# A change to a kernel

A Trainium2 kernel in raw Bass. Each change is traced through the code before it is run; then its result is given, and at the end why.

## The inputs

From the reference program:

~~~python
D_MODEL = 1024
BATCH = 1
SEQ = 256
DEPTH = 2
N_MIXERS = 2
N_RET_LAYERS = (DEPTH + 1) // 2
N_MLA_LAYERS = DEPTH // 2
DN_ALPHA = (2.0 * DEPTH) ** 0.25
DN_BETA = (8.0 * DEPTH) ** -0.25
LN_EPS = 1e-5
ROPE_BASE = 10000.0
RET_HEADS = 4
RET_DK = D_MODEL // RET_HEADS
RET_DV = 2 * RET_DK
RET_HK = RET_HEADS * RET_DK
RET_HV = RET_HEADS * RET_DV
RET_IN = 2 * RET_HK + 2 * RET_HV
RET_CHUNK = 128
MLA_HEADS = 8
MLA_NOPE = 128
MLA_ROPE = 64
MLA_VDIM = 128
MLA_Q_RANK = 384
MLA_KV_RANK = 256
MLA_IN = MLA_Q_RANK + MLA_KV_RANK + MLA_ROPE
MLA_QBLOCK = 128
PEER_HEADS = 8
PEER_NKEYS = 128
PEER_EXPERTS = PEER_NKEYS * PEER_NKEYS
PEER_DKEY = 256
PEER_HALF = PEER_DKEY // 2
PEER_TOPK = 16
PEER_TOKEN_BLOCK = 128
DEPTH_2 = 1
CHUNK = 64
QBLK = 128
MEM_LEN = 256
EPS = 1e-6
POOL_WIDTH = D_MODEL // 4
POOL_GROUPS = 4
POOL_GDIM = POOL_WIDTH // POOL_GROUPS
POOL_WINDOWS = (2, 4, 8, 16)
RWKV_WIDTH = D_MODEL // 4
RWKV_HEAD = 64
RWKV_HEADS = RWKV_WIDTH // RWKV_HEAD
def setup_inputs(seed=0):
    out = dict(first_inputs(seed))
    for name, value in second_inputs(seed + 1).items():
        if name != "x":
            out[name + "_2"] = value
    return out
def setup_inputs(seed=0):
    import zlib
    import numpy as np
    out = dict(_drawn_inputs(seed))
    spreads = {}
    factors = {'ret_gn_g': 8.0,
     'ret_gn_b': 7.889,
     'mla_q_norm': 8.0,
     'mla_kv_norm': 8.0,
     'mix_norm_g_2': 2.836,
     'pool_scale_2': 7.436,
     'rwkv_w2_2': 7.55,
     'rwkv_a0_2': 5.796,
     'rwkv_k_k_2': 6.921,
     'rwkv_k_a_2': 4.163,
     'rwkv_ln_w_2': 8.0,
     'rwkv_ln_b_2': 8.0,
     'diff_q_norm_2': 6.175,
     'diff_k_norm_2': 6.185,
     'diff_lk1_2': 4.37,
     'diff_lk2_2': 4.976,
     'diff_subln_2': 5.862,
     'xa_norm_g_2': 8.0,
     'mem_norm_g_2': 8.0,
     'xa_q_norm_2': 8.0,
     'xa_k_norm_2': 8.0,
     'ffn_norm_g_2': 12.47,
     'ffn_conv_b_2': 17.614}
    for name, (base, spread) in spreads.items():
        noise = np.random.default_rng([zlib.crc32(name.encode()), seed]).standard_normal(out[name].shape)
        drawn = base * np.exp(spread * noise) if base else spread * noise
        out[name] = __import__('jax').numpy.asarray(drawn.astype(out[name].dtype))
    for name, factor in factors.items():
        out[name] = (out[name] * factor).astype(out[name].dtype)
    return out
~~~

## The kernel

This version passes the check below. Parts that the changes do not touch are left out, as marked.

~~~python
from contextlib import ExitStack
import numpy as np
import concourse.bass as bass
from concourse import mybir
F32 = mybir.dt.float32
F32R = mybir.dt.float32r
I32 = mybir.dt.int32
U32 = mybir.dt.uint32
BF16 = mybir.dt.bfloat16
ALU = mybir.AluOpType
ACT = mybir.ActivationFunctionType
AX = mybir.AxisListType.X
P = 128
T = 256
TB = T // P
D = 1024
KD = D // P
BANK = 512
# ... lines 19 to 22 left out
ALPHA = 4.0 ** 0.25
# ... lines 24 to 30 left out
MLA_SCALE = float((NOPE + ROPE) ** -0.5)
PH, NK, TOPK = 8, 128, 16
# ... lines 33 to 62 left out
BY_ACT = ("ret_in0", "ret_in1", "ret_in2", "ret_in3", "ret_in4", "ret_in5", "ret_out",
# ... lines 64 to 66 left out
          "xa_wk_2", "xa_wq_2", "xa_wv_2", "xa_wo_2", "up0", "up1", "up2", "up3", "up4", "up5", "down")
# ... lines 68 to 78 left out
            "G1B", "U0", "ex3", "pT", "osq", "ort", "yrt", "mem0", "rT", "mem1"]
POOL_TOLD = ["pairs", "blank", "Qblank", "aoff1", "aoff2", "aoff3", "aoff4", "aoff5", "AB"]
NORMS = ("ln_mix_g", "ln_mix_b", "ln_ffn_g", "ln_ffn_b", "mix_norm_g_2", "xa_norm_g_2", "ffn_norm_g_2", "mem_norm_g_2")
# ... lines 82 to 87 stand in the diff
    return [(name, layer, k * P, P, ((c0, cols),)) for k in range(k_tiles)]
def weight_plan(phases):
    plan = []
    for phase in phases:
# ... lines 92 to 95 left out
        if phase.startswith("peer"):
# ... lines 97 to 99 left out
            plan.append((phase + "_u", [("u_turned", l, n, P, ((0, 1024),)) for n in range(NK)]))
            plan.append((phase + "_v", [("peer_v", l, n, P, ((0, 1024),)) for n in range(NK)]))
# ... lines 102 to 146 left out
    before = np.tile(np.concatenate([s < t, s <= t], 1).astype(np.float32), (2, 1))
# ... lines 148 to 153 left out
def columns(x):
    def cols(v, p):
# ... lines 156 to 182 left out
    def next(self):
        return self.mark(self.step)
    def mark(self, sem, by=1):
        n = self.counts.setdefault(id(sem), Count())
        self.last = (sem, n.up(by))
        return sem, by
# ... lines 189 to 193 left out
        self.served = served
# ... lines 195 to 213 left out
        self.base, self.at, self.end = base, start, start + size
# ... lines 215 to 226 left out
def build(nc, x, out, phases=PHASES):
    ctx = ExitStack()
    with ctx:
# ... lines 230 to 243 left out
        stats = lasting.take(4, 2, 6)
        mv = lasting.take(2, 2)
        var8 = lasting.take(8, 2)
        rstd = lasting.take(16)
# ... lines 248 to 284 left out
        def ps(b0, n, parts=P):
            return psum[0:parts, b0:b0 + n, :].rearrange("p a b -> p (a b)")
        ring_loaded = [sem(f"ring_loaded{n}") for n in range(RING)]
        chunks_done = sem("chunks_done")
        psum_for_vec, psum_for_act = sem("psum_for_vec"), sem("psum_for_act")
        vec_served, act_served = sem("vec_served"), sem("act_served")
        vec_for_act, act_for_vec = sem("vec_for_act"), sem("act_for_vec")
# ... lines 292 to 306 left out
        stored, out_ready = sem("stored"), sem("out_ready")
# ... lines 308 to 311 left out
        begin, end, n_chunks = {}, {}, 0
        for key, chunks in plan:
# ... lines 314 to 319 left out
        for key, chunks in plan:
# ... lines 321 to 337 left out
        def everywhere(ap, parts=P):
# ... lines 339 to 510 left out
        def _(sync):
# ... lines 512 to 518 left out
            def load(n, k, src):
                if n >= RING:
                    sync.wait_ge(*split_done(n - RING))
                cols = src.shape[-1] * (src.shape[1] if len(src.shape) == 3 else 1)
# ... lines 523 to 543 left out
            def mixer_params():
                sync.wait_ge(weights_ready, 2 * NK)
# ... lines 546 to 551 left out
            for key, chunks in plan:
                phase = key[:5]
                for i, (name, l, r0, k, runs) in enumerate(chunks):
                    if key.endswith("_v") and phase in experts_before:
                        if i < STORE_LAG:
                            keep_hidden(phase, NK - STORE_LAG + i)
                        fetch_hidden(phase, i)
                        src = x["peer_v"][l].rearrange("(i j) d -> i j d", j=NK)[i]
# ... lines 560 to 568 left out
                        sync.wait_ge(*pe_told.of("kT"))
                        sync.dma_start(A["mixers"]["mem"], x["mem_2"][0].rearrange("(b p) d -> p b d", p=P)).then_inc(mem_loaded, 16)
                    if key.endswith("_q1") and i == 3:
# ... lines 572 to 581 stand in the diff
            norms_at += len(norms.get(phase, []))
            loads[phase], norm_loads[phase] = 16 * at, 16 * norms_at
        @block.gpsimd
        def _(gp):
            own = Last(pool_step)
            def done():
                gp.wait_ge(*own.last)
            def pool_mixers(a):
# ... lines 590 to 593 left out
                gp.wait_ge(weights_ready, 2 * NK)
# ... lines 595 to 629 left out
            for phase in phases:
                if phase == "mla":
                    pool_mla(A[phase])
                if phase.startswith("peer"):
                    for n in range(begin[phase + "_u"], begin[phase + "_u"] + BY_POOL):
# ... lines 635 to 640 left out
        def _(pe):
            banks = Banks({"v": vec_served, "a": act_served})
            to_pe, act_to_pe = Count(), Count()
            def hold(bs):
                for who, served in banks.served.items():
                    owed = [banks.of[b][1] for b in bs if b in banks.of and banks.of[b][0] is served]
                    if owed:
                        pe.wait_ge(served, max(owed))
            def arrived(n):
                pe.wait_ge(*split_done(n))
            def parts(n):
                return ring_hi[:, n % SPLIT, :], ring_lo[:, n % SPLIT, :]
            def passes(o, a, b, first, last):
                for i, (p, q) in enumerate(((0, 0), (0, 1), (1, 0))):
                    mm = pe.matmul(o, a[p], b[q], start=(first and i == 0),
                                   stop=(last and i == 2), skip_group_check=True)
                return mm
# ... lines 658 to 670 stand in the diff
                        pe.wait_ge(vec_for_pe, to_pe.up())
                    if streamed and k % 2 == 0:
# ... lines 673 to 683 stand in the diff
                        for tb in range(TB):
                            for c in range(0, tiles, BANK):
                                todo.append((ps(b0 + 2 * tb + c // BANK, 1)[:, 0:min(BANK, tiles - c)],
                                             [v[:, tb * P:(tb + 1) * P] for v in act_],
                                             [v[:, c:min(c + BANK, tiles)] for v in w], True))
                    else:
                        for i in range(tiles):
                            todo.append((ps(b0 + i // 2, 1)[:, (i % 2) * T:(i % 2) * T + T],
                                         [v[:, i * P:(i + 1) * P] for v in w], act_, i % 2 == 0))
                    for i, (o, a, b, first) in enumerate(todo):
                        mm = passes(o, a, b, k == 0 and first, k == kk - 1)
# ... lines 695 to 702 stand in the diff
                for k in range(n_k):
                    for tb in range(TB):
                        mm = pe.transpose(ps(b0 + k // per, 1, k_rows)[:, (k % per) * T + tb * P:(k % per) * T + (tb + 1) * P],
                                          src(k, tb), ident)
                    if k == n_k // 2 - 1:
                        mm.then_inc(psum_for_vec, 1)
                mm.then_inc(psum_for_act if who == "va" else psum_for_vec, 1)
# ... lines 710 to 713 left out
            def stream_T(src, first=False, scaled=False, who="a"):
                hold(range(4))
                for tb in range(TB):
# ... lines 717 to 720 left out
                    for k in range(KD):
# ... lines 722 to 727 left out
                        if tb == TB - 1 and k % 2:
                            mm.then_inc(psum_for_act if who == "a" else psum_for_vec, 1)
# ... lines 730 to 735 left out
            def pe_retention(a):
# ... lines 737 to 756 left out
                mm.then_inc(psum_for_vec, 1)
                decayed = banks.lend(range(4, 8), "v")
                def heads(tb):
# ... lines 760 to 764 left out
                    mm.then_inc(psum_for_vec, 1)
# ... lines 766 to 791 left out
            def pe_peer(phase, a):
# ... lines 793 to 812 left out
                def hidden(i):
# ... lines 814 to 824 left out
                    mm.then_inc(chunks_done, 1)
                def turn_routes():
# ... lines 827 to 832 left out
                    mm.then_inc(psum_for_vec, 1)
# ... lines 834 to 847 left out
                for i in range(NK):
                    hidden(i)
                    if i == TURN_AFTER:
# ... lines 851 to 866 stand in the diff
                                           start=(i == 0 and w == 0), stop=(i == NK - 1 and w == 2), skip_group_check=True)
                    return mm
# ... lines 869 to 879 stand in the diff
            def pe_mla(a):
                hold(range(4, 8))
                panel("mla_in", hk, "tokens", 4, MLA_IN, streamed=True)
# ... lines 883 to 891 left out
                mm.then_inc(psum_for_vec, 1)
                pe.wait_ge(*banks.lend(range(3), "v"))
                toks = []
                for n in range(2):
                    b0 = 4 * (1 - n)
                    hold(range(b0, b0 + 3))
                    for k in range(3):
                        c = begin[f"mla_uq{n}"] + k
                        arrived(c)
                        w = [v[:, 0:768].rearrange("p (h e) -> p h e", h=4) for v in parts(c)]
# ... lines 902 to 909 left out
                        mm.then_inc(chunks_done, 1)
                    toks += [banks.lend([b0, b0 + 1], "a"), banks.lend([b0 + 2], "v")]
                for n in range(2):
                    b0 = 4 * (1 - n)
                    hold(range(b0, b0 + 4))
                    for k in range(2):
# ... lines 916 to 926 left out
                        mm.then_inc(chunks_done, 1)
# ... lines 928 to 938 left out
                for n in range(2):
                    hold(range(4 * n, 4 * n + 4))
                    for tb in range(TB):
# ... lines 942 to 948 left out
                        mm.then_inc(psum_for_vec, 1)
# ... lines 950 to 953 left out
                for n in range(2):
# ... lines 955 to 961 left out
                    mm.then_inc(psum_for_vec, 1)
# ... lines 963 to 1181 left out
            def pe_cross(a):
# ... lines 1183 to 1205 left out
                for tb in range(TB):
# ... lines 1207 to 1211 left out
                    mm.then_inc(psum_for_vec, 1)
# ... lines 1213 to 1220 left out
                mm.then_inc(psum_for_vec, 1)
# ... lines 1222 to 1269 left out
        def _(vec):
            own = Last(vec_step)
            psum_v, from_act = Count(), Count()
            def done():
                vec.wait_ge(*own.last)
# ... lines 1275 to 1281 left out
            def split_to(end_):
                while n_split.n < min(end_, n_chunks):
                    n = n_split.n
                    if n in pool_count:
                        n_split.up()
                        continue
                    k, wide = chunk_size[n]
                    if n in tile_count:
                        vec.wait_ge(tile_hi, tile_count[n])
                        lower(n % RING, n % SPLIT, split_count[n], k, wide)
                    else:
                        vec.wait_ge(ring_loaded[n % RING], 16 * (n // RING + 1))
                        if n >= SPLIT:
                            vec.wait_ge(chunks_done, n - SPLIT + 1)
                        round_to(ring_hi[0:k, n % SPLIT, 0:wide], ring[0:k, n % RING, 0:wide]).then_inc(chunk_hi, 1)
                        vec.wait_ge(chunk_hi, hi_count[n])
                        lower(n % RING, n % SPLIT, split_count[n], k, wide)
                    n_split.up()
            def more(k, key):
                split_to(min(n_split.n + k, end[key] + SPLIT))
            def panel_done(key):
                split_to(end[key] + SPLIT)
                vec.wait_ge(chunks_done, end[key])
            def moments(src, tb):
                for c in range(2):
                    vec.bn_stats(stats[:, 2 * tb + c, 0, :], src[:, tb, c * BANK:(c + 1) * BANK]).then_inc(*own.next())
                done()
                vec.bn_aggr(mv[:, tb, :], stats[:, 2 * tb:2 * tb + 2, 0, :]).then_inc(*own.next())
                done()
            def inverse_root(tb):
                r = rstd[:, tb:tb + 1]
# ... lines 1313 to 1315 left out
            def add_block(key, b0, tb, scale, mark):
                if tb == 0:
                    from_psum()
                else:
                    vec.wait_ge(chunks_done, end[key])
                if scale is None:
                    i = vec.tensor_tensor(h[:, tb, :], h[:, tb, :], ps(b0 + 2 * tb, 2), ALU.add)
# ... lines 1323 to 1338 stand in the diff
                inverse_root(1)
                yield 1
            def ln_stream(key, b0, phase, after):
                norm = A[phase]["norm"]
                for tb in ln_moments(key, b0):
                    vec.tensor_scalar(h[:, tb, :], h[:, tb, :], mv[:, tb, 0:1], rstd[:, tb:tb + 1],
                                      ALU.subtract, ALU.mult).then_inc(*own.mark(vec_for_pe))
                split_to(end[key] + 2)
                take_lows(FIRST_KEY[after])
                vec.wait_ge(norm_loaded, norm_loads[phase])
                for i, op in enumerate((ALU.mult, ALU.add)):
# ... lines 1350 to 1354 left out
            def ln_whole(key, b0, phase, after):
                norm = A[phase]["norm"]
                vec.memset(rstd[:, 15:16], RMS_EPS).then_inc(*own.next())
                vec.wait_ge(norm_loaded, norm_loads[phase])
                for tb in ln_moments(key, b0, between=lambda: turn_scale(0)):
                    vec.scalar_tensor_tensor(h[:, tb, :], h[:, tb, :], mv[:, tb, 0:1], norm[:, 0, :],
                                             ALU.subtract, ALU.mult).then_inc(*own.next())
                    done()
                    vec.scalar_tensor_tensor(h[:, tb, :], h[:, tb, :], rstd[:, tb:tb + 1], norm[:, 1, :],
                                             ALU.mult, ALU.add).then_inc(*own.mark(vec_for_act))
                    done()
                    if tb:
                        vec.tensor_copy(misc[:, 511:512], iota[:, 0:1]).then_inc(*own.mark(phase_done))
                        split_to(end[key] + 2)
                        turn_scale(1)
                take_lows(FIRST_KEY[after])
            def turn_scale(tb):
                r = rstd[:, 8 + tb:9 + tb]
                vec.wait_ge(act_for_vec, from_act.up())
                vec.reciprocal(r, r).then_inc(*own.next())
                done()
                vec.tensor_scalar(diag[:, tb, :], ident, r, None, ALU.mult).then_inc(*own.mark(vec_for_pe))
# ... lines 1377 to 1391 stand in the diff
                    vec.wait_ge(act_for_vec, from_act.up())
                    part = slice(2 * i, 2 * i + 2)
                    vec.tensor_tensor(hT[:, 1, part, :], turned_[:, part, :], hT[:, 0, part, :].bitcast(F32), ALU.subtract).then_inc(
# ... lines 1395 to 1397 left out
            def take_columns(ahead, g=None, b=None):
                for i in range(KD // 2):
                    from_psum()
                    for k in range(2 * i, 2 * i + 2):
                        src = ps(i, 1)[:, (k % 2) * T:(k % 2 + 1) * T]
                        if g is None:
                            op = vec.tensor_copy(full[:, k % 2, :], src)
                        elif b is None:
# ... lines 1406 to 1408 left out
                        op.then_inc(*(served() if k % 2 else own.next()))
# ... lines 1410 to 1417 left out
            def take_turned(dst, b0):
                vec.wait_ge(psum_for_vec, psum_v.up())
# ... lines 1420 to 1427 left out
            def feed(key, src, first=0):
                for k in range(first, end[key] - begin[key], 4):
                    if k >= KD:
                        split_to(begin[key] + k - 4 + SPLIT)
                        vec.wait_ge(chunks_done, begin[key] + k - 4)
# ... lines 1433 to 1438 left out
            def take_matrix(dst, b0=0):
                for i in range(2):
                    vec.wait_ge(psum_for_vec, psum_v.up())
                    take_split(dst[:, 0, 4 * i:4 * i + 4, :], dst[:, 1, 4 * i:4 * i + 4, :], b0 + 2 * i, 2)
            def reduced(dst, ang, turn, quarter):
                vec.tensor_scalar(turn, ang, 1.0 / (2 * np.pi), 0.25 if quarter else 0.0, ALU.mult, ALU.add).then_inc(*own.next())
# ... lines 1445 to 1458 left out
            def vec_retention(a, phase):
# ... lines 1460 to 1467 left out
                vec.tensor_copy(a["turn"], a["ang"]).then_inc(*own.mark(vec_for_act))
# ... lines 1469 to 1510 left out
                def normed(tb):
                    from_psum()
                    for hd in range(RET_HEADS):
                        vec.bn_stats(stats[:, hd, 0, :], ps(4 + hd, 1)).then_inc(*own.next())
                    done()
                    for hd in range(RET_HEADS):
                        vec.bn_aggr(var8[:, 4 * tb + hd, :], stats[:, hd, 0, :]).then_inc(*own.next())
                    done()
                    r = rstd[:, 4 * tb:4 * tb + 4]
                    vec.tensor_scalar(r, var8[:, 4 * tb:4 * tb + 4, 1], LN_EPS, None, ALU.add).then_inc(*own.mark(vec_for_act))
# ... lines 1521 to 1533 left out
                def gated(half, ahead):
                    cols = slice(1024 * half, 1024 * (half + 1))
                    vec.wait_ge(*silu_done[half])
                    for tb in range(TB):
                        y = a["y"][:, tb, cols]
                        vec.tensor_tensor(y, y, a["g"][:, tb, cols], ALU.mult).then_inc(*(own.mark(vec_for_pe) if tb else own.next()))
# ... lines 1540 to 1555 left out
                split_to(begin["ret_out"] + 6)
                turned(hT, 0)
                ln_stream("ret_out", 4, phase, "peer0")
            def rms_stream(src, dst, gain, loaded):
                for tb in range(TB):
                    for c in range(2):
                        vec.bn_stats(stats[:, 2 * tb + c, 0, :], src[:, tb, c * BANK:(c + 1) * BANK]).then_inc(*own.next())
                done()
                for tb in range(TB):
                    vec.bn_aggr(mv[:, tb, :], stats[:, 2 * tb:2 * tb + 2, 0, :]).then_inc(*own.next())
                done()
                r = rstd[:, 0:TB]
                vec.tensor_tensor(r, mv[:, :, 0], mv[:, :, 0], ALU.mult).then_inc(*own.next())
                done()
                vec.scalar_tensor_tensor(r, r, RMS_EPS, mv[:, :, 1], ALU.add, ALU.add).then_inc(*own.mark(vec_for_act))
# ... lines 1571 to 1575 left out
                done()
                for tb in range(TB):
                    vec.tensor_scalar(dst[:, tb, :], dst[:, tb, :], rstd[:, tb:tb + 1], None, ALU.mult).then_inc(
                        *(own.mark(vec_for_pe) if tb == TB - 1 else own.next()))
# ... lines 1580 to 1589 stand in the diff
                    vec.tensor_copy(misc[:, 511:512], iota[:, 0:1]).then_inc(*own.mark(phase_done))
                    done()
            def softmax(src, p, top, total, last):
# ... lines 1593 to 1595 left out
                vec.tensor_tensor(rows_, src, bcast(top, 2, T), ALU.subtract).then_inc(*own.mark(vec_for_act))
# ... lines 1597 to 1603 left out
            def served():
                return own.mark(vec_served)
            def from_psum():
                vec.wait_ge(psum_for_vec, psum_v.up())
            def rooted(v, scale, eps):
                vec.tensor_scalar(v, v, scale, eps, ALU.mult, ALU.add).then_inc(*own.mark(vec_for_act))
# ... lines 1610 to 1613 left out
            def vec_mla(a, phase):
                half = ROPE // 2
                split_to(end["mla_in"] + 2)
                vec.wait_ge(chunks_done, end["mla_in"])
# ... lines 1618 to 1620 left out
                vec.tensor_scalar(r[:, 2:4], r[:, 2:4], 1.0 / KV_RANK, LN_EPS, ALU.mult, ALU.add).then_inc(*own.mark(vec_for_act))
# ... lines 1622 to 1654 left out
                for i in range(2):
                    b0 = 4 * (1 - i)
                    panel_done(f"mla_ukv{i}")
                    vec.tensor_copy(a["v"][:, :, i * BANK:(i + 1) * BANK],
                                    ps(b0 + 2, 2).rearrange("p (b c) -> p b c", b=TB)).then_inc(*served())
                def tops(n, tb):
# ... lines 1661 to 1664 left out
                    vec.tensor_scalar(top, top, -MLA_SCALE, None, ALU.mult).then_inc(*own.mark(vec_for_act))
# ... lines 1666 to 1688 left out
            def vec_mixers(a):
                cols, zm, z = a["cols"], a["zm"], a["z"]
# ... lines 1691 to 1717 left out
                for hb in range(2):
                    vec.tensor_scalar(a["kk"][:, hb, :], k_[:, hb, :], cols[:, 2, hb:hb + 1], None, ALU.mult).then_inc(*own.next())
# ... lines 1720 to 1735 left out
                vec.tensor_tensor(a["kk"], a["kk"], a["kk2"], ALU.mult).then_inc(*own.next())
# ... lines 1737 to 1840 left out
                for b in range(1, LEVELS):
# ... lines 1842 to 1847 left out
                    for half, us in zip("AB", HALVES):
                        part = slice(us[0], us[-1] + 1)
# ... lines 1850 to 1931 left out
                def take_mem(half):
                    part = slice(4 * half, 4 * half + 4)
# ... lines 1934 to 1946 left out
            def vec_cross(a, phase):
# ... lines 1948 to 1964 left out
                vec.tensor_tensor(gain, gain, a["cols"][:, 1, :], ALU.mult).then_inc(*own.next())
# ... lines 1966 to 2012 left out
                for half in range(2):
                    part = slice(4 * half, 4 * half + 4)
# ... lines 2015 to 2063 left out
            def vec_peer(a, phase):
# ... lines 2065 to 2134 left out
                def take_routes():
                    rest = a["rest"]
                    vec.wait_ge(psum_for_vec, psum_v.up())
# ... lines 2138 to 2211 left out
        def _(act):
            own = Last(act_step)
            psum_a, from_vec = Count(), Count()
            def done():
                act.wait_ge(*own.last)
# ... lines 2217 to 2223 left out
            def hi_to(end_):
                while ahead.n < end_:
                    n = ahead.n
                    k, wide = chunk_size[n]
                    act.wait_ge(ring_loaded[n % RING], 16 * (n // RING + 1))
                    if n >= SPLIT:
                        act.wait_ge(chunks_done, n - SPLIT + 1)
                    act.activation(ring_hi[0:k, n % SPLIT, 0:wide], ring[0:k, n % RING, 0:wide], ACT.Copy).then_inc(tile_hi, 1)
                    ahead.up()
# ... lines 2233 to 2240 left out
            def root(v):
                act.wait_ge(vec_for_act, from_vec.up())
                act.activation(v, v, ACT.Sqrt).then_inc(*own.mark(act_for_vec))
            def mean_root(tb):
                act.wait_ge(vec_for_act, from_vec.up())
                r = rstd[:, 8 + tb:9 + tb]
                act.activation(A["mixers"]["zm"].rearrange("p a b -> p (a b)")[:, 0:D], h[:, tb, :], ACT.Square, accum_out=r).then_inc(*own.next())
                done()
                act.activation(r, r, ACT.Sqrt, scale=1.0 / D, bias=rstd[:, 15:16]).then_inc(*own.mark(act_for_vec))
            def columns_by_act(key, g, b=None):
                act.wait_ge(input_loaded, 32)
                for i in range(KD // 2):
                    act.wait_ge(psum_for_act, psum_a.up())
                    for k in range(2 * i, 2 * i + 2):
                        src = ps(i, 1)[:, (k % 2) * T:(k % 2 + 1) * T]
                        mark = own.mark(act_served) if k % 2 else own.next()
                        if b is None:
                            act.activation(turned_[:, k, :], src, ACT.Copy, scale=g[:, k:k + 1]).then_inc(*mark)
                        else:
                            act.activation(turned_[:, k, :], src, ACT.Identity, scale=g[:, k:k + 1], bias=b[:, k:k + 1]).then_inc(*mark)
                    done()
                    part = slice(2 * i, 2 * i + 2)
                    act.activation(hT[:, 0, part, :], turned_[:, part, :], ACT.Copy).then_inc(*own.mark(act_for_vec))
# ... lines 2264 to 2270 stand in the diff
                columns_by_act(after, g, b)
                hi_to(begin[after] + 8)
            def act_retention(a):
# ... lines 2274 to 2278 left out
                act.activation(lg, lg, ACT.Ln, scale=-1.0, bias=1.0).then_inc(*own.mark(act_for_vec))
                hi_to(SPLIT + 1)
                act.wait_ge(vec_for_act, from_vec.up())
# ... lines 2282 to 2284 left out
                act.wait_ge(vec_for_act, from_vec.up())
                dec = a["decay"].rearrange("p a b -> p (a b)")
                act.activation(dec, dec, ACT.Exp).then_inc(*own.mark(act_for_vec))
                for n, b0 in enumerate((4, 0, 0, 0)):
                    key = f"ret_in{n + 2}"
                    if n == 2:
                        hi_to(begin[key] + 6)
                        root(rstd[:, 0:4])
# ... lines 2293 to 2296 left out
                    act.wait_ge(chunks_done, end[key])
# ... lines 2298 to 2302 left out
            def in_place(v, func, **kw):
                act.wait_ge(vec_for_act, from_vec.up())
# ... lines 2305 to 2312 left out
            def act_mla(a):
                hi_to(end["mla_in"] + 2)
                act.wait_ge(chunks_done, end["mla_in"])
                for tb in range(TB):
                    for i, (c0, w) in enumerate(((0, Q_RANK), (Q_RANK, KV_RANK))):
                        act.activation(a["sq"][:, tb, c0:c0 + w], ps(4 + 2 * tb, 2)[:, c0:c0 + w], ACT.Square,
                                       accum_out=rstd[:, 2 * i + tb:2 * i + tb + 1]).then_inc(
                            *(own.mark(act_for_vec) if tb and i else own.next()))
                root(rstd[:, 0:4])
                for key, dst in (("mla_uq", "qnT"), ("mla_ukv", "knT")):
                    for n in range(2):
                        hi_to(end[f"{key}{n}"] + 2)
                        act.wait_ge(chunks_done, end[f"{key}{n}"])
# ... lines 2326 to 2330 left out
                for n in range(2):
                    for tb in range(TB):
                        act.wait_ge(vec_for_act, from_vec.up())
                        for i in range(4):
                            act.activation(a["p"][n][:, tb, i, :], ps(4 * n + 2 * tb + i // 2, 1)[:, (i % 2) * T:(i % 2 + 1) * T], ACT.Exp,
                                           scale=MLA_SCALE, bias=a["top"][:, n, tb, i:i + 1], accum_out=a["sum"][:, n, tb, i:i + 1]
# ... lines 2337 to 2340 left out
            def act_mixers(a):
# ... lines 2342 to 2358 left out
                def slots(n, b0, dst, name):
                    hi_to(end[f"slots{n}"] + 2)
                    act.wait_ge(chunks_done, end[f"slots{n}"])
# ... lines 2362 to 2373 left out
                for w, (dst, name) in enumerate((("sg", "lw"), ("a", "a"))):
                    for hb in range(2):
                        act.activation(a[dst][:, hb, :], ps(4 + w, 1)[:, hb * T:(hb + 1) * T], ACT.Sigmoid,
                                       bias=a["cols"][:, w, hb:hb + 1]).then_inc(*(tell(name) if hb else own.next()))
# ... lines 2378 to 2385 left out
                act.activation(flat(a["Pd"]), flat(a["L"]), ACT.Exp, scale=-DECAY).then_inc(*tell("Pd"))
                act.activation(flat(a["Pi"]), flat(a["L"]), ACT.Exp, scale=DECAY).then_inc(*tell("Pi"))
                from_vec_("Lp")
                act.activation(flat(a["Pp"]), flat(a["Pp"]), ACT.Exp, scale=-DECAY).then_inc(*tell("Pp"))
# ... lines 2390 to 2415 left out
                act.wait_ge(chunks_done, end["pool_in"])
                act.activation(a["pv"][:, :, 0:POOL_W], ps(1, 3).rearrange("p (b c) -> p b c", c=BANK)[:, 0::2, 0:POOL_W], ACT.Copy).then_inc(*tell("pl"))
# ... lines 2418 to 2469 left out
                def mem_half(half, b0):
                    from_pe(f"memT{half}")
                    gains_ = norm_col("mem_norm_g_2", 0)
                    for k in range(4 * half, 4 * half + 4):
                        act.activation(a["memT"][:, k, :], ps(b0 + k % 4 // 2, 1)[:, (k % 2) * T:(k % 2 + 1) * T], ACT.Copy,
                                       scale=gains_[:, k:k + 1]).then_inc(*own.next())
                    done()
                    part = slice(4 * half, 4 * half + 4)
                    act.activation(hTm[:, 0, part, :], a["memT"][:, part, :], ACT.Copy).then_inc(*tell(f"mem{half}"))
# ... lines 2479 to 2489 left out
            def act_cross(a):
# ... lines 2491 to 2498 left out
                act.wait_ge(chunks_done, end["xa_wk_2"])
# ... lines 2500 to 2507 left out
                for i in range(KD):
                    act.activation(a["kT"][:, i, :], ps(4 + i // 2, 1)[:, (i % 2) * T:(i % 2 + 1) * T], ACT.Copy,
                                   scale=a["cols"][:, 0, i % 2:i % 2 + 1]).then_inc(*(own.mark(act_served) if i == 7 else own.next()))
                hi_to(end["xa_wq_2"] + 2)
                act.wait_ge(chunks_done, end["xa_wq_2"])
# ... lines 2513 to 2521 left out
                act.wait_ge(vec_for_act, from_vec.up())
                qinv = a["qinv"].rearrange("p b h -> p (b h)")
                act.activation(qinv, qinv, ACT.Sqrt).then_inc(*own.mark(act_for_vec))
                act.wait_ge(vec_for_act, from_vec.up())
                for tb in range(TB):
                    for i in range(XH):
                        act.activation(a["p"][:, tb, i, :], ps(4 + 2 * tb + i // 2, 1)[:, (i % 2) * T:(i % 2 + 1) * T], ACT.Exp,
                                       scale=a["qinv"][:, tb, i:i + 1], bias=a["top"][:, tb, i:i + 1], accum_out=a["sum"][:, tb, i:i + 1]
# ... lines 2530 to 2534 left out
                act.wait_ge(chunks_done, end["xa_wv_2"])
                act.activation(a["v"][:, 0, :], ps(0, 2), ACT.Copy).then_inc(*own.mark(act_served))
                hi_to(end["xa_wv_2"] + 3)
                for half in range(2):
# ... lines 2539 to 2547 stand in the diff
                    w = min(4, FF_TILES - 4 * n)
                    hi_to(end[f"up{n}"] + 4)
                    act.wait_ge(vec_for_act, from_vec.up())
                    v = a["conv"][:, n % 2, 0:w, :].rearrange("p a b -> p (a b)")
                    act.activation(v, v, ACT.Gelu).then_inc(*own.mark(act_for_vec))
                hi_to(end["down"])
            def act_peer(a, phase):
                first_u, first_v = begin[phase + "_u"], begin[phase + "_v"]
                d0, base, G = experts_before[phase], gates_before[phase], a["G"]
                def round_tile(n):
                    act.wait_ge(ring_loaded[n % RING], 16 * (n // RING + 1))
                    act.wait_ge(chunks_done, n - SPLIT + 1)
# ... lines 2560 to 2568 left out
                def hidden(i):
                    if i >= 3:
                        act.wait_ge(hid_stored[i % 3], stored_by(d0, i - 3))
                    act.wait_ge(chunks_done, first_u + i + 1)
                    act.activation(hid[:, i % 3, :], ps(HIDDEN_BANKS[i % 4], 1)[:, 0:T], ACT.Gelu).then_inc(gelu_done, 1)
                def weigh(i):
                    act.wait_ge(multiplied, d0 + i + 1)
                    if i >= 3:
                        act.wait_ge(chunks_done, first_v + i - 2)
# ... lines 2578 to 2580 left out
                act.wait_ge(chunks_done, end[phase + "_q1"])
# ... lines 2582 to 2588 left out
                for i in range(2 * NK):
                    if i + 3 < 2 * NK:
                        round_tile(first_u + i + 3)
                    if i < NK:
# ... lines 2593 to 2597 left out
                    if 0 <= i + 3 - NK < NK:
                        weigh(i + 3 - NK)
                    if i == NK + 24:
                        act.wait_ge(weights_ready, d0 + 16)
                        load_params(phase)
                    if i == ANGLES_AT + 2 and phase == "peer0":
                        mla = A["mla"]
                        act.wait_ge(vec_for_act, from_vec.up())
                        act.activation(mla["cos"], mla["cos"], ACT.Sin).then_inc(*own.next())
                        act.activation(mla["sin"], mla["sin"], ACT.Sin).then_inc(*own.mark(act_for_vec))
                ahead.n = end[phase + "_v"]
                if phase == "peer0":
# ... lines 2610 to 2617 stand in the diff
                if n:
                    act.wait_ge(phase_done, n)
                if not phase.startswith("peer"):
# ... lines 2621 to 2650 left out
~~~

## The check

Each version is built for the chip and then run in the instruction-level simulator with its race detector on. The run must end, and the outputs must be finite and agree with the reference within bounds. A version can fail by a data race, a semaphore race, a deadlock, NaN or inf, wrong values, a read of memory that it has not written, or a refusal by the build. The simulator fills memory that was never written with NaN and refuses most reads of bytes that still belong to an earlier tile. The race detector takes semaphore waits and drains, with what follows from them, as order. Queue order serves between TensorE's matmuls and transposes, except in the row-tile case below; on another engine it does not order a compute instruction's write after an earlier compute instruction's read, whatever the distance. It also counts as data races, when nothing orders them, two engines on one PSUM bank and 32-partition quadrant, reads included; two matmuls from different row tiles of one tiling mode into one bank and quadrant; and two Pool instructions in which different Q7 cores both read or both write the same 16 partitions, the cores being counted from each operand's start partition. A wait on an engine's compute instruction covers its earlier compute instructions. Most reads of SBUF or PSUM bytes last written under another tensor's name are refused, padding included.

## Change 1, to the kernel above

~~~diff
--- before.py
+++ after.py
@@ -82,6 +82,7 @@
 FIRST_KEY = {"retention": "ret_in0", "peer0": "peer0_q0", "mla": "mla_in", "peer1": "peer1_q0", "mixers": "slots0",
              "cross": "xa_wk_2", "ffn": "up0"}
 LAST_KEY = ("mix_out",)
+QUARTERS = ((0, 0), (0, 1), (1, 0), (1, 1))
 BY_BLOCK = {"ret_out": 3, "mla_out": 3, "xa_wo_2": 3, "down": 3}
 PHASES = ("retention", "peer0", "mla", "peer1", "mixers", "cross", "ffn")
 def rows(name, layer, k_tiles, c0, cols):
@@ -572,10 +573,11 @@
                         load_keys(phase)
                     if key.endswith("_u") and i >= STORE_LAG:
                         keep_hidden(phase, i - STORE_LAG)
-            for tb in range(TB):
-                sync.wait_ge(out_ready, tb + 1)
-                sync.dma_start(out[0, tb * P:(tb + 1) * P, :], h[:, tb, :]).then_inc(stored, 16)
-            sync.wait_ge(stored, 16 * TB)
+            for n, (tb, c) in enumerate(QUARTERS):
+                sync.wait_ge(out_ready, n + 1)
+                cols = slice(c * BANK, (c + 1) * BANK)
+                sync.dma_start(out[0, tb * P:(tb + 1) * P, cols], h[:, tb, cols]).then_inc(stored, 16)
+            sync.wait_ge(stored, 16 * len(QUARTERS))
         loads, norm_loads, at, norms_at = {}, {}, 0, 0
         for phase in phases:
             at += len(params.get(phase, []))
@@ -658,13 +660,10 @@
             def panel(key, lhs, form, b0, tiles, fed=None, streamed=False, between=None):
                 kk = end[key] - begin[key]
                 tail = kk - BY_BLOCK.get(key, 0)
-                def block_of(k, tb):
-                    n, act_ = begin[key] + k, lhs(k)
-                    for c in range(0, tiles, BANK):
-                        mm = passes(ps(b0 + 2 * tb + c // BANK, 1), [v[:, tb * P:(tb + 1) * P] for v in act_],
-                                    [v[:, c:c + BANK] for v in parts(n)], k == 0, k == kk - 1)
-                    return mm
-                for k in range(kk):
+                def quarter(k, tb, c):
+                    return passes(ps(b0 + 2 * tb + c, 1), [v[:, tb * P:(tb + 1) * P] for v in lhs(k)],
+                                  [v[:, c * BANK:(c + 1) * BANK] for v in parts(begin[key] + k)], k == 0, k == kk - 1)
+                for k in range(tail):
                     if between is not None:
                         between(k)
                     if fed is not None and k >= fed and k % 4 == 0:
@@ -673,11 +672,6 @@
                         pe.wait_ge(vec_for_pe, to_pe.up())
                     n = begin[key] + k
                     arrived(n)
-                    if k >= tail:
-                        mm = block_of(k, 0)
-                        if k == kk - 1:
-                            mm.then_inc(psum_for_vec, 1)
-                        continue
                     w, act_ = parts(n), lhs(k)
                     todo = []
                     if form == "tokens":
@@ -695,8 +689,15 @@
                         if key in LAST_KEY and k == kk - 1 and i == len(todo) // 2 - 1:
                             mm.then_inc(psum_for_vec, 1)
                     mm.then_inc(chunks_done, 1)
-                for k in range(tail, kk):
-                    block_of(k, 1).then_inc(chunks_done, 1)
+                for tb, c in QUARTERS if tail < kk else ():
+                    for k in range(tail, kk):
+                        if tb == 0 and c == 0:
+                            arrived(begin[key] + k)
+                        mm = quarter(k, tb, c)
+                        if tb and c:
+                            mm.then_inc(chunks_done, 1)
+                    if not (tb and c):
+                        mm.then_inc(psum_for_vec, 1)
             def transpose_in(src, n_k, k_rows=P, b0=0, who="vv"):
                 per = BANK // T
                 nb = n_k // per
@@ -851,16 +852,16 @@
                         turn_routes()
                     for g in group_after.get(i, []):
                         gates(g)
-                def output(i, tb):
+                def output(i, tb, cs=(0, 1)):
                     buf, v = i % 3, parts(v0 + i)
-                    if tb == 0:
+                    if tb == 0 and 0 in cs:
                         arrived(v0 + i)
                         pe.wait_ge(weights_ready, d0 + i + 1)
                     if i == 0:
                         hold([2 * tb, 2 * tb + 1])
                     if i == 0 and tb == 1:
                         pe.wait_ge(gelu_done, d0 + NK)
-                    for c in range(2):
+                    for c in cs:
                         for w, (p, q) in enumerate(((0, 0), (0, 1), (1, 0))):
                             mm = pe.matmul(ps(2 * tb + c, 1), tile_w[:, buf, p, tb * P:(tb + 1) * P],
                                            v[q][:, c * BANK:(c + 1) * BANK],
@@ -869,11 +870,13 @@
                 for i in range(NK - 3):
                     output(i, 0)
                     output(i, 1).then_inc(chunks_done, 1)
-                for i in range(NK - 3, NK):
-                    mm = output(i, 0)
-                mm.then_inc(psum_for_vec, 1)
-                for i in range(NK - 3, NK):
-                    output(i, 1).then_inc(chunks_done, 1)
+                for tb, c in QUARTERS:
+                    for i in range(NK - 3, NK):
+                        mm = output(i, tb, (c,))
+                        if tb and c:
+                            mm.then_inc(chunks_done, 1)
+                    if not (tb and c):
+                        mm.then_inc(psum_for_vec, 1)
                 banks.lend(range(4), "v")
             def turn_p(p, b0):
                 return transpose_in(lambda k, tb: p[:, tb, k // TB, (k % TB) * P:(k % TB + 1) * P], 8, b0=b0, who="va")
@@ -1323,16 +1326,30 @@
                 else:
                     i = vec.scalar_tensor_tensor(h[:, tb, :], h[:, tb, :], scale, ps(b0 + 2 * tb, 2), ALU.mult, ALU.add)
                 i.then_inc(*mark())
+            def add_quarter(key, b0, tb, c, scale, mark):
+                if tb and c:
+                    vec.wait_ge(chunks_done, end[key])
+                else:
+                    from_psum()
+                part = h[:, tb, c * BANK:(c + 1) * BANK]
+                if scale is None:
+                    i = vec.tensor_tensor(part, part, ps(b0 + 2 * tb + c, 1), ALU.add)
+                else:
+                    i = vec.scalar_tensor_tensor(part, part, scale, ps(b0 + 2 * tb + c, 1), ALU.mult, ALU.add)
+                i.then_inc(*mark())
             def ln_moments(key, b0, between=None):
                 split_to(end[key])
                 for tb in range(TB):
                     if tb:
-                        split_to(end[key] + 1)
                         inverse_root(0)
                         yield 0
-                    add_block(key, b0, tb, ALPHA, served if tb else own.next)
-                    done()
-                    moments(h, tb)
+                    for c in range(2):
+                        add_quarter(key, b0, tb, c, ALPHA, served if tb and c else own.next)
+                        done()
+                        vec.bn_stats(stats[:, 2 * tb + c, 0, :], h[:, tb, c * BANK:(c + 1) * BANK]).then_inc(*own.next())
+                    done()
+                    vec.bn_aggr(mv[:, tb, :], stats[:, 2 * tb:2 * tb + 2, 0, :]).then_inc(*own.next())
+                    done()
                     vec.tensor_scalar(rstd[:, tb:tb + 1], mv[:, tb, 1:2], LN_EPS, None, ALU.add).then_inc(*own.mark(vec_for_act))
                 if between is not None:
                     between()
@@ -1377,15 +1394,15 @@
             def rms_turned(key, b0, after):
                 split_to(end[key])
                 vec.memset(rstd[:, 15:16], RMS_EPS).then_inc(*own.next())
-                add_block(key, b0, 0, None, lambda: own.mark(vec_for_act))
-                split_to(end[key] + 1)
-                add_block(key, b0, 1, None, served)
+                for tb, c in QUARTERS:
+                    add_quarter(key, b0, tb, c, None, served if tb and c else (lambda: own.mark(vec_for_act)) if c else own.next)
                 done()
                 vec.tensor_copy(misc[:, 510:511], iota[:, 0:1]).then_inc(*own.mark(vec_for_act))
                 vec.tensor_copy(misc[:, 511:512], iota[:, 0:1]).then_inc(*own.mark(phase_done))
                 turn_scale(0)
+                split_to(end[key] + 1)
+                turn_scale(1)
                 split_to(end[key] + 2)
-                turn_scale(1)
                 take_lows(after)
             def take_lows(ahead):
                 for i in range(KD // 2):
@@ -1580,10 +1597,11 @@
                 done()
             def add_stream(key, b0):
                 split_to(end[key] + SPLIT - 1)
-                for tb in range(TB):
-                    if key == "down":
-                        add_block(key, b0, tb, None, lambda: own.mark(out_ready))
-                    else:
+                if key == "down":
+                    for tb, c in QUARTERS:
+                        add_quarter(key, b0, tb, c, None, lambda: own.mark(out_ready))
+                else:
+                    for tb in range(TB):
                         add_block(key, b0, tb, None, served if tb else own.next)
                 done()
                 if key != "down":
@@ -2264,7 +2282,7 @@
                     if i:
                         hi_to(begin[key] + i + 2)
             def border(key, after, g, b):
-                hi_to(end[key] + 1)
+                hi_to(end[key])
                 root(rstd[:, 0:1])
                 hi_to(end[key] + 2)
                 root(rstd[:, 1:2])
@@ -2539,9 +2557,10 @@
                     act.wait_ge(psum_for_act, psum_a.up())
                     act.activation(hT[:, 0, 4 * half:4 * half + 4, :], ps(4 + 2 * half, 2).rearrange("p (k t) -> p k t", t=T),
                                    ACT.Copy).then_inc(*own.mark(act_for_vec))
+                hi_to(end["xa_wo_2"])
                 for tb in range(TB):
+                    mean_root(tb)
                     hi_to(end["xa_wo_2"] + 1 + tb)
-                    mean_root(tb)
                 columns_by_act("up0", norm_col("ffn_norm_g_2", 0))
             def act_ffn(a):
                 for n in range(6):
@@ -2610,8 +2629,8 @@
                     border("peer0_v", "mla_in", *gains["peer0"])
                 else:
                     for tb in range(TB):
+                        root(rstd[:, tb:tb + 1])
                         hi_to(begin["slots0"] + 1 + tb)
-                        root(rstd[:, tb:tb + 1])
                         mean_root(tb)
                     columns_by_act("slots0", norm_col("mix_norm_g_2", 0))
             for n, phase in enumerate(phases):
~~~

### Trace

1. Hunks in order.
- `QUARTERS` lists (tb, c) pairs.
- The sync tail issues four output DMAs on `out_ready` 1..4 and waits `stored` 64.
- `panel`: the main loop stops at `tail`. The last three chunks run per quarter, one bank each, with three `psum_for_vec` increments and `chunks_done` on the fourth quarter.
- `output` gains `cs`; the last three peer_v chunks run per quarter on banks 0..3.
- `add_quarter` is new. `ln_moments`, `rms_turned` and `add_stream("down")` use it, with `split_to` calls moved or dropped.
- ScalarE: `border`, the cross ending and the peer1 ending move `hi_to` relative to the roots.

2. Increment and wait counts. In the `panel` tail, (0,0), (0,1) and (1,0) each give `psum_for_vec` +1, and (1,1) gives `chunks_done` three times. `add_quarter` calls `from_psum()` for the first three and waits `chunks_done, end[key]` for the last: 3 against 3. Peer `output` gives the same 3 and 3. `ret_out`, `mla_out`, `xa_wo_2` and `down` are in `BY_BLOCK`. `mix_out` is not: tail = kk, the tuple is empty, and its single increment at `len(todo) // 2 - 1` suits `add_block`, still used by `add_stream`. The call of `rms_turned` is left out; its ScalarE partner is printed only for `xa_wo_2`.

3. PSUM banks. With b0 = 4, quarter (0,0) writes bank 4 for k = kk-3..kk-1, then increments. VectorE reads `ps(4, 1)` while TensorE writes bank 5. TensorE never returns to bank 4 within the panel. The Trainium skill's PSUM page says matmuls complete in program order, so the increment on the last matmul covers the bank's earlier ones. No `start` flag recurs at k >= tail; in the peer, `start` needs i == 0 and the quarters have i >= 125. Except for `down`, whose quarters mark `out_ready`, the lent banks are returned by the single `served` on quarter (1,1), after the earlier reads on that queue.

4. Waits removed from the tail. The old loop ran `between(k)`, the `fed` wait (k % 4 == 0) and the `streamed` wait (k % 2 == 0) for tail chunks too; the new loop runs them only below `tail`. For kk = 16 the tail is 13, 14, 15, and for kk = 8 it is 5, 6, 7: neither has a multiple of 4. `streamed=True` is printed for `mla_in`, which is not in `BY_BLOCK`; the calls for the output panels are left out.

5. `down` is different. `min(4, FF_TILES - 4 * n)` over six groups suggests 21 to 23 tiles, so k = 20 would lie in the tail and any `fed` wait there disappears. Can TensorE read the operands of k = 20 before VectorE writes them? The value of `SPLIT` is left out, but 3 fits `BY_BLOCK` and the `border` edit. Chunk 20 is split only by `split_to(end[key] + SPLIT - 1)` in `add_stream`, whose `lower` is a VectorE instruction behind the writes of the `down` operands. TensorE still runs `arrived(begin[key] + k)` in quarter (0,0), and a wait on an engine's compute instruction covers its earlier compute instructions. So `arrived` replaces the lost wait, if the left-out writes of those operands are VectorE's. An unconsumed `vec_for_pe` count is harmless, since `down` is the last panel.

6. Could holding `chunks_done` until the fourth quarter deadlock? Splitting the last tail chunk, end-1, waits `chunks_done` >= end-3, given by k = tail-1. Three tail chunks fill three split slots. Between quarters TensorE waits for nothing but `arrived`, satisfied by `split_to(end[key])` and `hi_to(end)`. All increments therefore arrive without VectorE consuming a bank.

7. `border`: ScalarE does `hi_to(end)`, root 0, `hi_to(end+2)`, root 1. Chunk end+1 waits `chunks_done` end-1, which TensorE gives unaided. Its load needs at most `split_done` of end+1-RING, an already split chunk for any ring of two or more. VectorE's dropped `split_to(end+1)` is made up by `split_to(end+2)` in `ln_stream` and `ln_whole`.

8. peer1. `vec_for_act` marks: rstd0, h0, rstd1, h1. ScalarE consumes root 0, mean_root 0, root 1, mean_root 1. Answers are taken by `inverse_root(0)`, `turn_scale(0)` through `between`, `inverse_root(1)`, `turn_scale(1)`. Orders agree, and the `hi_to` calls need only finished TensorE chunks and their ring loads, which wait for already split chunks.

9. Cross. VectorE marks `vec_for_act` on quarter (0,1); (0,0) and the memset of `rstd[:, 15:16]` are earlier on the queue, so `mean_root(0)` reads complete data. (1,0) uses `own.next`, (1,1) `served`, then `done()` and the `misc[:, 510:511]` mark for `mean_root(1)`. VectorE's `split_to(end+1)` may need `tile_hi` of chunk end, given by ScalarE's `hi_to(end + 1)` after `mean_root(0)`; `turn_scale(1)` then waits for `mean_root(1)`, whose mark is already out. No cycle.

10. Same-engine hazards in `ln_moments`: add (0,0), `done()`, `bn_stats` into stats[2tb]; the next add touches other columns of `h`, so nothing overlaps. `done()` precedes the second `bn_stats`, and another precedes `bn_aggr`. `own.last` follows whichever semaphore was marked, `vec_served` included. Operands are [128, 512] fp32 with one PSUM input.

11. Peer `output`: for i = 125, 126, 127 the buffers `i % 3` are distinct. `weigh(127)` waits `first_v + 125`, meaning chunk 124 done. `arrived` and `weights_ready` are waited in (0,0) and cover later quarters.

12. Output DMAs: `out_ready` rises once per quarter, with two disjoint column halves per row block. `stored` is waited only at the full 64. The DMA of (0,0) reads columns VectorE no longer writes.

13. Weighing: every printed count matches and no wait cycle appears. The riskiest access is TensorE's read of the k = 20 operand in `down`, closed by `arrived(begin[key] + k)` behind the later VectorE split. What remains is in left-out panel arguments (`between`, `streamed`) and the left-out writes of the `down` operands. The forecast is a pass.

Verdict before the run: it passes the check (chance of passing: 80 in 100).

### Result

The version passed the check. It also gave the right result on a Trainium2 chip.

## Why change 1 passed

A near version deadlocked:

~~~text
DeadlockException: Deadlock detected!
simulate(): machine quiescent with 65 timeline(s) still parked — deadlock:
  core 0 I-166: parked on SemWait { wait: SyncWait { sync_type: semaphore, id: 131, ant_name: Some("chunk_split"), wait_mode: sem_ge_imm, wait_value: Some(51), wait_reg: None }, receive_overhead_ns: 0 }
  core 0 I-21293: parked on SemWait { wait: SyncWait { sync_type: semaphore, id: 130, ant_name: Some("tile_hi"), wait_mode: sem_ge_imm, wait_value: Some(51), wait_reg: None }, receive_overhead_ns: 7 }
[cut]
~~~

From that version to this one:

~~~diff
--- before.py
+++ after.py
@@ -2283,4 +2283,5 @@
                         hi_to(begin[key] + i + 2)
             def border(key, after, g, b):
+                hi_to(end[key])
                 root(rstd[:, 0:1])
                 hi_to(end[key] + 2)
@@ -2557,4 +2558,5 @@
                     act.activation(hT[:, 0, 4 * half:4 * half + 4, :], ps(4 + 2 * half, 2).rearrange("p (k t) -> p k t", t=T),
                                    ACT.Copy).then_inc(*own.mark(act_for_vec))
+                hi_to(end["xa_wo_2"])
                 for tb in range(TB):
                     mean_root(tb)
~~~

The easiest place to break is ScalarE's work just before the first root of a boundary. VectorE opens `ln_moments` and `rms_turned` with `split_to(end[key])`, and for a chunk rounded by ScalarE that runs `vec.wait_ge(tile_hi, tile_count[n])`. ScalarE's `root` and `mean_root` first wait on `vec_for_act`, which VectorE marks only after that split and the first additions. ScalarE must therefore finish rounding all of the panel's chunks before it enters the root. `hi_to(end[key])` in `border` and `hi_to(end["xa_wo_2"])` in the cross ending do that. They can complete: for chunk end-1 `hi_to` waits `chunks_done` for an earlier chunk, which TensorE gives before the quarters.

The near version lacks both lines. Its message shows a wait for `tile_hi` 51, which in the printed code only VectorE's `split_to` makes, and one for `chunk_split` 51, by an engine that needs the split VectorE never made. Which `split_to` call it was is not printed. If the six `ret_in` panels hold eight chunks each, 51 is the third chunk of `ret_out`, so it may be a call before `split_to(end[key])`, such as `split_to(begin["ret_out"] + 6)`; VectorE's mark lies behind that one too. ScalarE would be parked in `root` or `mean_root`; the cut message does not show it. Which boundary stopped first is not printed, likely one in `border`. The rule comes from the code, and the message fits it: a rounding that VectorE waits for before its next mark must precede ScalarE's wait for that mark.

The trace in hindsight. Step 6 comes nearest: TensorE's `arrived` is "satisfied by `split_to(end[key])` and `hi_to(end)`". It does not say that the second must precede the root. Step 7 lists `hi_to(end)` before root 0 but tests only the later chunk end+1. Step 9 tests the same loop for `split_to(end+1)` and passes over `hi_to(end["xa_wo_2"])`. Step 13 ranks the `down` operand as riskiest, while the near run broke on the rounding order.

Steps 5, 6 and 7 rest on a guessed `SPLIT` of 3, and step 5 also on the left-out writes of the `down` operands and a guessed range for `FF_TILES`. The pass settles, for the simulator, the doubts about those writes, `between` and `streamed`; the right result on the chip is a separate observation.

To carry over. When chunk preparation is moved around a handshake between two engines, check that everything the second engine must prepare for the first engine's next mark stands before the second engine's wait for that mark.
